# A change to a kernel

A Trainium2 kernel in raw Bass. Each change is traced through the code before it is run; then its result is given, and at the end why.

## The inputs

From the reference program:

~~~python
D_MODEL = 2048
BATCH = 1
SEQ = 256
DEPTH = 1
CHUNK = 64
HEAD_DIM = 64
D_MIX = D_MODEL
A_WIDTH = D_MIX // 4
B_WIDTH = D_MIX // 4
C_WIDTH = D_MIX // 4
D_WIDTH = D_MIX - A_WIDTH - B_WIDTH - C_WIDTH
A_HEADS = A_WIDTH // HEAD_DIM
B_HEADS = B_WIDTH // HEAD_DIM
C_HEADS = C_WIDTH // (2 * HEAD_DIM)
A_DECAY_LORA = 64
A_ICLR_LORA = 64
A_GATE_LORA = 128
B_LEFT_CHUNKS = 8
B_BAND = (B_LEFT_CHUNKS + 1) * CHUNK
REL_CLIP = 128
T5_BUCKETS = 32
T5_MAX_DIST = 128
Q_BLOCK = 128
CONV_WIDTH = 3
N_GROUPS = 4
EXPERTS_PER_GROUP = 8
N_EXPERTS = N_GROUPS * EXPERTS_PER_GROUP
TOP_K_IN_GROUP = 2
EXPERT_HIDDEN = 256
RMS_EPS = 1e-6
RWKV_GN_EPS = 64e-5
SUBLN_EPS = 1e-5
NEG_INF = -1e30
A_COLS = 3 * A_WIDTH + A_DECAY_LORA + A_ICLR_LORA + A_GATE_LORA
B_COLS = 3 * B_WIDTH
C_COLS = 3 * C_WIDTH
D_COLS = 3 * D_WIDTH
IN_COLS = A_COLS + B_COLS + C_COLS + D_COLS
kernel_name = "hybrid_parallel_heads_streaming_encoder"
~~~

The reference program's inputs, by name, type and shape:

~~~text
x: float32 [1, 256, 2048]
w_in: float32 [1, 2048, 6400]
w_out: float32 [1, 2048, 2048]
norm_mix: float32 [1, 2048]
norm_ffn: float32 [1, 2048]
norm_final: float32 [2048]
rwkv_mu: float32 [1, 1792]
rwkv_w0: float32 [1, 512]
rwkv_w2: float32 [1, 64, 512]
rwkv_a0: float32 [1, 512]
rwkv_a2: float32 [1, 64, 512]
rwkv_g2: float32 [1, 128, 512]
rwkv_k_k: float32 [1, 512]
rwkv_k_a: float32 [1, 512]
rwkv_r_k: float32 [1, 8, 64]
rwkv_gn_w: float32 [1, 512]
rwkv_gn_b: float32 [1, 512]
band_rel_bias: float32 [1, 8, 257]
t5_rel_bias: float32 [32, 4]
diff_lambda_q1: float32 [1, 64]
diff_lambda_k1: float32 [1, 64]
diff_lambda_q2: float32 [1, 64]
diff_lambda_k2: float32 [1, 64]
diff_subln_w: float32 [1, 128]
conv_w: float32 [1, 3, 512]
router_group_w: float32 [1, 2048, 4]
router_group_b: float32 [1, 4]
router_expert_w: float32 [1, 2048, 32]
router_expert_b: float32 [1, 32]
expert_w_gate: float32 [1, 32, 2048, 256]
expert_w_up: float32 [1, 32, 2048, 256]
expert_w_down: float32 [1, 32, 256, 2048]
~~~

## The kernel

This version passes the check below. Parts that the changes do not touch are left out, as marked.

~~~python
from contextlib import ExitStack
import math
import numpy as np
import concourse.bass as bass
from concourse import mybir
P = 128
SEQ, DM = 256, 2048
NM = SEQ // P
KT = DM // P
CH = 64
HD = 64
AW = DM // 4
# ... lines 13 to 15 left out
U = 256
NU_IN = IN_COLS // U
NU_OUT = DM // U
NG_IN = 4 * NU_IN
NG = 4 * (NU_IN + NU_OUT)
NA = A_COLS // U
LEAD, NHI = 3, 4
NGR, NEX, EH = 4, 8, 256
NW, NW_LATER = 10, 8
CAP = 64
NPAIR = NEX // 2
ROUNDS = SEQ // CAP
REL = 128
# ... lines 29 to 34 stand in the diff
    starts = [(-255, 15), (-90, 14), (-63, 13), (-45, 12), (-31, 11), (-22, 10), (-15, 9), (-11, 8),
              (-7, 7), (-6, 6), (-5, 5), (-4, 4), (-3, 3), (-2, 2), (-1, 1), (0, 0), (1, 17), (2, 18),
              (3, 19), (4, 20), (5, 21), (6, 22), (7, 23), (8, 24), (12, 25), (16, 26), (23, 27),
              (32, 28), (46, 29), (64, 30), (91, 31)]
    t = np.zeros((T5B, SPAN), np.float32)
    for n, (r, b) in enumerate(starts):
# ... lines 41 to 43 left out
def constants():
    i, j = np.arange(P)[:, None], np.arange(P)[None, :]
    ident = np.eye(P)
    row, col = np.arange(P)[:, None] % CH, np.arange(CH)[None, :]
    gram = np.stack([col > row, col >= row], 1)
    lev0 = (row // 2 == col // 2) & (row % 2 == 1) & (col % 2 == 0)
    levels_t = []
    b = 1
    while b < CH:
        levels_t.append(((col // (2 * b)) == (row // (2 * b))) & (col % (2 * b) >= b) & (row % (2 * b) < b))
        b *= 2
    levels_t = np.stack(levels_t, 1)
    ident64 = row == col
# ... lines 57 to 64 stand in the diff
    ALU, ACT, AX = mybir.AluOpType, mybir.ActivationFunctionType, mybir.AxisListType.X
    ctx = ExitStack()
    with ctx:
        def sb(name, shape, dt=f32):
            return ctx.enter_context(nc.sbuf_tensor(name, shape, dt))
        def sem(name):
            return ctx.enter_context(nc.semaphore(name))
        KB = 256
        parts = ((0, 32), (32, 112), (112, 192))
        arena = [sb(f"arena{lo}", [P, (up - lo) * KB]) for lo, up in parts]
        arena_base = nc.sbuf_base - parts[-1][1] * 1024
        def at_r(name, kb, *shape):
            return nc.alloc_sbuf_tensor_at(name, [P] + list(shape), f32r, offset=arena_base + int(kb * 1024))
        def at(kb, *shape):
            n = int(np.prod(shape))
            part, (lo, up) = next((a, b) for a, b in zip(arena, parts) if b[0] <= kb < b[1])
            assert kb * KB + n <= up * KB
            v = part[:, int((kb - lo) * KB):int((kb - lo) * KB) + n]
            names = " ".join(f"d{i}" for i in range(len(shape)))
            if len(shape) == 1:
                return v
            return v.rearrange(f"p ({names}) -> p {names}", **{f"d{i}": s for i, s in enumerate(shape) if i})
# ... lines 87 to 100 left out
        kk, iclr, kmod = at(138, AT, SEQ), at(142, AT, SEQ), at(146, AT, SEQ)
        bh, kh = iclr, kmod
        AR = at(150, AT, 2, SEQ)
        Gt = at(158, NM, 8, HD)
        nat = at(162, 3, NM, AW)
        biasB, biasC = at(174, 8, 3 * P), at(186, 4, 3 * P)
        NK = at(126, 2, 8, 2, 2, CH)
        X, XT = at(100, 2, 8, CH), at(104, 2, 8, CH)
        T1, CT = at(80, 2, 8, CH), at(96, 2, 8, CH)
        H2 = at(96, NM, 8, HD)
        S = [at(84, AT, 2 * HD), at(86, AT, 2 * HD)]
        Gs, Us = at(146, 8, HD), at(148, 8, HD)
        Yn, ysq = at(120, NM, 8, HD), at(124, 8, HD)
        qB, kB, vB = at(92, AT, SEQ), at(108, AT, SEQ), at(88, NM, AW)
        qC, kC, vC = at(112, AT, SEQ), at(116, AT, SEQ), at(142, NM, AW)
        EX = at(126, 2, 2, 3 * P)
        PT = at(132, 2, 3, P)
        yc, sq_junk = at(135, NM, P), at(136, P)
        Dq = at(150, 2, 3, 2, SEQ)
        Du, Dt = at(137, 2, SEQ + 2), at(139.25, 2, SEQ + 2)
        x2p = at(48, NM, KT, P)
        rw, x2b = at(176, KT, 36), [at(kb, NM, 512) for kb in (184, 188, 180)]
# ... lines 123 to 132 stand in the diff
            nonlocal o
            o += n
            return const[:, o - n:o]
        ident = cut(P)
        m_gram = cut(2 * CH)
        m_levt = cut(6 * CH).rearrange("p (l t) -> p l t", l=6)
# ... lines 139 to 145 stand in the diff
        lora = sb("lora", [P, AW])
        g2 = sb("g2", [P, AW])
        gnw, gnb = lora, g2
        xTn = [t[:, :].rearrange("p (j n) -> p j n", j=2) for t in (lora, g2)]
        hb = lora[:, :].rearrange("p (s n) -> p s n", s=2)
        th = g2[:, :].rearrange("p (s n) -> p s n", s=2)
# ... lines 152 to 158 stand in the diff
        rb = sb("rb", [P, 36])
        st = sb("st", [P, 64])
        bon = sb("bon", [P, NM, 8])
        pend = sb("pend", [P, AT, 4])
        mx, nmx, rsum, rinv = (sb(n, [P, 2, 2, 2]) for n in ("mx", "nmx", "rsum", "rinv"))
        cst = sb("cst", [P, NM, 4])
# ... lines 165 to 173 stand in the diff
        rt = sb("rt", [P, NM, 16])
        keys = sb("keys", [P, NM, (ROUNDS * NGR + 1) * NPAIR])
        ovf = sb("ovf", [P, NP16 + 1])
        ovi = sb("ovi", [P, 1], i32)
        coef = sb("coef", [P, 2, 3])
        Sel = sb("Sel", [P, NM, P])
        gain_tp, gain_pt = at(178.5, KT), sb("gain_pt", [P, KT])
        SelT = sb("SelT", [P, 2, NM, P], f32r)
        ssq = sb("ssq", [P, NM, 4])
        bank = [ctx.enter_context(nc.psum_tensor(f"bank{i}", [P, 512], f32)) for i in range(8)]
        K, PJ = bank[:6], bank[6:]
        def x_bank(b):
            return (K + [PJ[1], K[0]])[b]
        rel_dram = nc.dram_tensor("rel_scratch", [8, 512], f32)
        x2_dram = nc.dram_tensor("x2_scratch", [SEQ, DM], f32)
        t5_dram = nc.dram_tensor("t5_scratch", [4, SPAN], f32)
        x_ld = [sem(f"x_ld{m}") for m in range(NM)]
        gain_ld, par_ld, par2_ld, par3_ld, const_ld = (sem(n) for n in ("gain_ld", "par_ld", "par2_ld", "par3_ld", "const_ld"))
# ... lines 192 to 194 left out
        x2_ld = [sem(f"x2_ld{n}") for n in range(3)]
        x2_st = [sem(f"x2_st{n}") for n in range(4)]
# ... lines 197 to 230 left out
        def wait_unit(eng, i, k, later):
            if later:
                eng.wait_ge(later_ld[k % NW_LATER], (i - NGR) * LAND_LATER + 16 * (k // NW_LATER + 1))
            else:
                n = i * NU_GROUP + k
                halved = n >= NW if n % NW < 4 else n % NW >= 5
                parts = n // NW + 1 + (1 if halved else 0)
                eng.wait_ge(moe_ld[n % NW], 16 * parts)
# ... lines 239 to 266 left out
        def _(sp):
            for m in range(NM):
                sp.dma_start(xs[:, m, :], x_v[m]).then_inc(x_ld[m], 16)
            def moe_unit(g, k, later=False, half=None):
                h, u = k // NUQ, k % NUQ
                dst, ld = ((wslot[k % NW_LATER], later_ld[k % NW_LATER]) if later else
                           (wslot[(g * NU_GROUP + k) % NW], moe_ld[(g * NU_GROUP + k) % NW]))
                src = (wg_v, wu_v)[u % 4 // 2][g][h][u // 4][u % 2] if u < 8 else wd_v[g][h][(u - 8) // 2][u % 2]
                if half is not None:
                    cols_ = slice(half * DM, (half + 1) * DM)
# ... lines 277 to 283 stand in the diff
                    if n >= 2:
                        sp.wait_ge(s["gran_used"], 4 * (n - 2) + 2 * half + 2)
                    dst = ring[:, n % 2, 2 * half:2 * half + 2, :].rearrange("p q c -> p (q c)")
                    if n < NU_IN:
                        dst = dst.rearrange("p (t c) -> p t c", t=KT // 2)
                        src = w_in_v[:, half * (KT // 2):(half + 1) * (KT // 2), order[n] * U:(order[n] + 1) * U]
                    else:
                        nb, kh_ = (n - NU_IN) // 2, (n - NU_IN) % 2
                        t0 = (2 * kh_ + half) * (KT // 4)
                        dst = dst.rearrange("p (t c) -> p t c", t=KT // 4)
                        src = w_out_v[:, t0:t0 + KT // 4, nb * 2 * U:(nb + 1) * 2 * U]
                    sp.dma_start(dst, src).then_inc(ring_ld[n % 2][half], 16)
                if n == NU_IN:
                    sp.wait_ge(s["sm_done"], sm_count(NBH + NCH - 1))
                    for nb in range(3):
                        sp.dma_start(x2b[nb], x_cols[:, :, nb * 512:(nb + 1) * 512]).then_inc(x2_ld[nb], 16)
                if n in (NU_IN + 4, NU_IN + 6):
                    store_x2((n - NU_IN) // 2 - 2)
                if n == NU_IN + 6:
                    sp.wait_ge(s["tx_ps"], 1)
                    sp.wait_ge(s["x2p_done"], NM)
                    sp.wait_ge(x2_st[0], 16)
                    sp.dma_start(x2b[0], x_cols[:, :, 3 * 512:4 * 512]).then_inc(x2_ld[0], 16)
                if NU_IN + 2 <= n < NU_IN + 7:
                    if n == NU_IN + 3:
                        sp.wait_ge(s["ylo_done"], YD1)
                    moe_unit(0, n - NU_IN - 2)
            sp.wait_ge(s["gran_used"], NG - 6)
            moe_unit(0, 5, half=0)
            sp.wait_ge(s["gran_used"], NG - 4)
            moe_unit(0, 5, half=1)
            for k in (8, 9):
                moe_unit(0, k, half=0)
            store_x2(2)
# ... lines 318 to 324 stand in the diff
            for half in range(2):
                for k in range(NW, NW + 4):
                    if half == 0:
                        sp.wait_ge(s["gate_half"], 2 if k < NW + 2 else 4)
                    else:
                        sp.wait_ge(s[used_up(k)], k // 2 + 1)
                    moe_unit(0, k, half=half)
            for g in range(NGR):
                for k in range(NW + 4 if g == 0 else 0, NU_GROUP if g < NGR - 1 else NU_GROUP - 4):
                    sp.wait_ge(s[used_up(k)], (g * NU_GROUP + k) // 2 + 1)
                    moe_unit(g, k)
            for st_ in range(2):
                for part in range(2):
                    for a in range(2):
                        k = NU_GROUP - 4 + 2 * st_ + a
                        sp.wait_ge(s[used_up(k)], ((NGR - 1) * NU_GROUP + k) // 2 + 1)
                        dst, src = (v.rearrange("p (k n) -> p k n", k=2)[:, :, part * 1024:part * 1024 + (512 if st_ + part == 2 else 1024)]
                                    for v in (wslot[((NGR - 1) * NU_GROUP + k) % NW], wd_v[NGR - 1][1][st_][a]))
                        sp.dma_start(dst, src).then_inc(tail_ld[st_][part], 16)
            for a in range(2):
                k = NU_GROUP - 2 + a
                dst, src = (v.rearrange("p (k n) -> p k n", k=2)[:, :, 1536:2048]
                            for v in (wslot[((NGR - 1) * NU_GROUP + k) % NW], wd_v[NGR - 1][1][1][a]))
                sp.dma_start(dst, src).then_inc(ring_ld[0][0], 16)
            sp.wait_ge(s["route_done"], 1)
            more = sp.value_load(ovi[0:1, 0:1], min_val=0, max_val=1)
            with sp.If(more):
                for n in ("low_used", "high_used"):
                    sp.wait_ge(s[n], NGR * NU_GROUP // 2 + CREDIT)
                for nb in range(4):
                    sp.wait_ge(x2_st[nb], 16)
                sp.dma_start(x2o_nat, x2_cols).then_inc(x2o_ld, 16)
                with sp.Fori(1, ROUNDS) as r:
                    with sp.Fori(0, NGR) as j:
                        for k in range(NU_GROUP):
                            sp.wait_ge(s[used_up(k)], (r * NGR + j) * (NU_GROUP // 2) + (k // 2 + 1 + CREDIT - NW_LATER // 2))
                            moe_unit(j, k, True)
            quads = more * (2 * NGR * (ROUNDS - 1)) + 2 * NGR
            for n in ("low_used", "high_used"):
                sp.wait_ge(s[n], quads * (NUQ // 2) + (CREDIT - 2))
            sp.wait_ge(s["ga_ev"], more * (8 * NGR * (ROUNDS - 1) + 4) + 8 * NGR)
            sp.dma_start(gain3, bc(A["norm_final"])).then_inc(gain3_ld, 16)
            for m in range(NM):
                for half in range(2):
                    sp.wait_ge(s[("go", "sq3_done")[m]], 2 * half + (2, 10)[m])
                    part = slice(half * 1024, (half + 1) * 1024)
                    sp.dma_start(out_v[m][:, part], x2n[:, m, part]).then_inc(out_st, 16)
            sp.wait_ge(out_st, 32 * NM)
# ... lines 373 to 375 left out
        def _(pool):
            step = Steps(pool, pool_)
            G = nc.gpsimd
            loads = [
# ... lines 380 to 384 left out
                (lora[0:64, :], A["rwkv_w2"][0]), (lora[64:128, :], A["rwkv_a2"][0]), (g2[:, :], A["rwkv_g2"][0]),
# ... lines 386 to 390 left out
            def rsqrt(t):
                pool.wait_ge(s["var_ready"], step.count.get(s["rstd_done"], 0) + 1)
                half = mhalf[:, 0:1]
                if len(t.shape) == 3:
                    half = half.unsqueeze(2)
                step(G.tensor_tensor(t, t, half.to_broadcast(list(t.shape)), ALU.pow), s["rstd_done"])
            step(G.memset(mhalf[:, :], -0.5))
            step(G.memset(zeros[:, :].bitcast(f32), 0.0), s["pool_ones"])
            step(G.memset(ones[:, :], 1.0), s["pool_ones"])
            rsqrt(st[:, 0:1])
# ... lines 401 to 406 stand in the diff
            pool.dma_start(rel_dram[:, :], relx[:, :]).then_inc(rel_st, 16)
            pool.wait_ge(s["t5_ev"], 1)
            pool.dma_start(t5_dram[:, :], t5x[:, :]).then_inc(rel_st, 16)
            pool.wait_ge(rel_st, 32)
            for m in range(NM):
# ... lines 412 to 420 left out
            for i in range(10):
                if i >= 2:
                    pool.wait_ge(s["t1_ps"], i - 1)
                step(G.tensor_tensor(CT[:, i % 2], NK[:, i % 2, :, 0, 0, :],
                                     m_levt[:, i // 2 + 1:i // 2 + 2, :].to_broadcast([P, 8, CH]), ALU.mult), s["ct_done"])
# ... lines 426 to 453 left out
            pool.dma_start(gain_pt[:, :], A["norm_ffn"].rearrange("l (p t) -> p (l t)", t=KT)).then_inc(par2_ld, 16)
            pool.dma_start(rw[:, :, 0:NGR], A["router_group_w"].rearrange("l (t p) g -> p (l t) g", t=KT)).then_inc(par2_ld, 16)
            pool.dma_start(rw[:, :, NGR:36], A["router_expert_w"].rearrange("l (t p) g -> p (l t) g", t=KT)).then_inc(par2_ld, 16)
# ... lines 457 to 469 left out
        def _(act):
            step = Steps(act, act_)
            A_ = nc.scalar.activation
            def copy(dst, src, signal=None, **kw):
                step(A_(dst, src, ACT.Copy, **kw), signal)
            act.dma_start(const[:, 0:P], A["const"][:, 0:P]).then_inc(const_ld, 16)
# ... lines 476 to 478 left out
            act.wait_ge(const_ld, 16)
# ... lines 480 to 483 left out
            act.dma_start(const[:, P:], A["const"][:, P:]).then_inc(const_ld, 16)
            act.wait_ge(gain_ld, 17)
            A_(gain1, PJ[0][:, 0:KT], ACT.Copy).then_inc(gain_ld, 1)
# ... lines 487 to 498 left out
            def evac(n):
                act.wait_ge(s["gran_used"], 4 * n + 4)
                i = (n - NA) % 6
                src = PJ[n % 2][:, :]
                if n < NA + 6:
                    if i == 0:
                        act.wait_ge(rel_st, 32)
                    dst = B_dst[i]
                elif n < NA + 12:
                    dst = C_dst[i]
                else:
                    if i == 0:
                        act.wait_ge(s["ynat_done"], 2)
                    dst = D_dst[i]
# ... lines 513 to 517 left out
            def split_hi():
# ... lines 519 to 524 left out
                if g >= NHI:
                    act.wait_ge(s["gran_used"], g - NHI + 1)
                A_(hi[:, g % NHI, :], ring[:, n % 2, q, :], ACT.Copy).then_inc(s["hi_done"], 1)
# ... lines 528 to 534 left out
            def keep(n):
                act.wait_ge(s["gran_used"], 4 * n + 4)
# ... lines 537 to 667 left out
            def square_block(nb):
                for m in range(NM):
                    act.wait_ge(s["wo_ev"], 2 * nb + m + 1)
                    cells = slice(32 * nb, 32 * nb + 32)
                    step(A_(x2p[:, m, :, cells], x2b[nb % 3][:, m, :].rearrange("p (t q) -> p t q", t=KT),
                            ACT.Square, accum_out=ssq[:, m, nb:nb + 1]), s["sq_done"])
            def rows_permuted(nb):
                for m in range(NM):
                    copy(x2p[:, m, :, 32 * nb:32 * nb + 32], x2b[nb % 3][:, m, :].rearrange("p (q t) -> p t q", t=KT), s["x2p_done"])
            def logit_rows(nb):
                act.wait_ge(s["tx_ps"], nb + 1)
                if nb >= 1:
                    act.wait_ge(s["lgm_ps"], nb)
                copy(xTn[0], PJ[0][:, :].rearrange("p (j n) -> p j n", j=2), s["txa_ev"])
            for nb in range(3):
                advance(NG_IN + 8 * (nb + 1) - pos["pe"])
                square_block(nb)
                advance(3)
                logit_rows(nb)
# ... lines 687 to 698 stand in the diff
                A_(SelT[:, par], bank[1][:, 0:2 * P].rearrange("p (m n) -> p m n", m=2),
                   ACT.Copy).then_inc(s["selT_ev"], 1)
            def y_high(q, n, dst):
                if isinstance(q, int) and q == 0:
                    act.wait_ge(x2_st[3], 16)
                A_(dst, bank[4 + n][:, :], ACT.Copy).then_inc(s["yg_hi"], 1)
            def quad(q, i, h, first=False, last=False):
                def tanh(st_):
# ... lines 707 to 709 left out
                    A_(th[:, st_, :], bank[7 if last and st_ else 2 + st_][:, 0:EH], ACT.Tanh, scale=coef[:, h, 2:3]).then_inc(s["th_done"], 1)
                def hT_copy(st_):
                    act.wait_ge(s["hT_ps"], q * 2 + (st_ + 1))
                    A_(hT[:, st_], bank[(4, 7)[st_] if last else 0][:, 0:2 * P].rearrange("p (a b) -> p a b", a=2),
                       ACT.Copy).then_inc(s["hT_ev"], 1)
# ... lines 715 to 738 left out
            with act.If(more):
                selT_copy(2 * NGR, 0)
                act.wait_ge(x2o_ld, 16)
                for m in range(NM):
                    A_(x2o[:, m], x2o_nat[:, m, :].rearrange("p (q t) -> p t q", t=KT), ACT.Copy).then_inc(s["x2o_done"], 1)
# ... lines 744 to 766 left out
        def _(pe):
            MM = nc.tensor.matmul
            def T(dst, src):
                return nc.tensor.transpose(dst, src, ident)
            pe.sem_inc(s["low_used"], CREDIT)
            pe.sem_inc(s["high_used"], CREDIT)
            pe.wait_ge(const_ld, 16)
# ... lines 774 to 779 left out
            nc.tensor.transpose(PJ[0][:, 0:KT], gain_nat, ident[0:KT, 0:KT]).then_inc(gain_ld, 1)
# ... lines 781 to 790 left out
            pe.wait_ge(s["pool_ones"], 2)
            def in_granule(n, q):
# ... lines 793 to 802 left out
                for h in range(2):
                    half = slice(h * P, (h + 1) * P)
                    for tt in range(4):
                        t = 4 * q + tt
                        if order[n] in natural:
                            pairs = [(xTr[:, a, t, half], w[:, tt, :]) for a, w in ((0, wh), (1, wh), (0, wl))]
                        else:
                            pairs = [(w[:, tt, half], xTr[:, a, t, :]) for w, a in ((wh, 0), (wh, 1), (wl, 0))]
                        for k, (a, b) in enumerate(pairs):
                            ins = MM(PJ[n % 2][:, h * U:(h + 1) * U], a, b, start=h + q + tt + k == 0,
                                     stop=h == 1 and q == 3 and tt == 3 and k == 2)
                return ins
            def out_granule(n, q):
                nb, kh_ = (n - NU_IN) // 2, (n - NU_IN) % 2
                if kh_ == 0 and q == 0 and nb >= 2:
                    pe.wait_ge(s["wo_ev"], 2 * (nb - 1))
# ... lines 819 to 822 left out
                wl = ring_r[:, n % 2, q, :].rearrange("p (t c) -> p t c", t=2)
                for m in range(NM):
                    o_, tok = K[2 * (nb % 2) + m][:, :], slice(m * P, (m + 1) * P)
                    for tt in range(2):
                        t = 8 * kh_ + 2 * q + tt
# ... lines 828 to 833 stand in the diff
                    g = pos["g"]
                    pos["g"] += 1
                    n, q = divmod(g, 4)
                    pe.wait_ge(s["lo_done"], g + 1)
                    ins = in_granule(n, q) if n < NU_IN else out_granule(n, q)
                    ins.then_inc(s["gran_used"], 1)
            granules(8)
            pe.wait_ge(const_ld, 32)
# ... lines 842 to 847 left out
            for c in range(AT):
                MM(K[c // 2][:, (c % 2) * SEQ:(c % 2 + 1) * SEQ], lora[0:64, c * P:(c + 1) * P], mA[0:64, 12, :],
                   start=True, stop=True)
                MM(K[2 + c // 2][:, (c % 2) * SEQ:(c % 2 + 1) * SEQ], lora[64:128, c * P:(c + 1) * P],
# ... lines 852 to 919 left out
            def xu(i):
# ... lines 921 to 926 left out
                for k in range(8):
                    for a in range(2):
                        x_, t_ = XT[chunk(a), e, k, :], T1[chunk(a), e, k, :]
                        o_ = (chunk(a), slice(k * CH, (k + 1) * CH))
# ... lines 931 to 1031 left out
            def values(i):
                pe.wait_ge(s["pt_ev"], i + 1)
                pt = PT[:, i % 2]
                if i < NBH:
# ... lines 1036 to 1038 left out
                    o_ = K[4 + h // 2 % 2][HD * (h % 2):HD * (h % 2) + HD, :]
# ... lines 1040 to 1042 left out
                    MM(o_[:, P:2 * P], v_[:, 1, :], pt[:, 2, :], start=False, stop=True).then_inc(s["o_ps"], 1)
# ... lines 1044 to 1073 left out
            def keep_clock(k):
                for _ in range(k):
                    MM(bank[0][:, 0:U], ident, const[:, P:P + U], start=True, stop=True)
            def rows_transpose(nb):
                if nb == 0:
                    pe.wait_ge(s["pj_evac"], NU_IN - NA)
# ... lines 1080 to 1094 stand in the diff
                    pe.wait_ge(s["rw_scaled"], 1)
                pe.wait_ge(s["txa_ev"], nb + 1)
                for j in range(4):
                    if j == 2:
# ... lines 1099 to 1105 stand in the diff
                granules(3)
                rows_transpose(nb)
                granules(1)
# ... lines 1109 to 1122 stand in the diff
                pe.wait_ge(s["sel_done"], q + 1)
                for m in range(NM):
                    ins = T(bank[1][:, m * P:(m + 1) * P], Sel[:, m, :])
                ins.then_inc(s["selT_ps"], 1)
            def coefs(hq):
                for a in range(2):
                    for m in range(NM):
                        ins = MM(bank[0][CAP * a:CAP * a + CAP, 0:3], Sel[:, m, CAP * a:CAP * a + CAP],
                                 cwr[:, m, 2 * hq + a, :], start=m == 0, stop=m == NM - 1)
                    ins.then_inc(s["coef_ps"], 1)
            def gather(b, bk, src):
                for k in range(4):
                    t = 4 * b + k
                    for m in range(NM):
                        ins = MM(bk[:, k * P:(k + 1) * P], src[:, m, t, :], Sel[:, m, :], start=m == 0, stop=m == NM - 1)
                ins.then_inc(s["ga_ps"], 1)
            def residual_first():
                for n in range(4):
                    MM(bank[n][:, :].rearrange("p (q t) -> p t q", t=KT), ident, x2p[:, 0, :, 32 * n:32 * n + 32],
                       start=True, stop=False)
            def scatter(par, m, bk, src, on_top=False):
                MM(bk[:, :], SelT[:, par, m, :], src[:, 0, :], start=not on_top, stop=False)
                MM(bk[:, :], SelT[:, par, m, :], src[:, 1, :], start=False, stop=True).then_inc(s["sct_ps"], 1)
            def quad(q, i, h, first=False, last=False, later=False):
                nxt = (h + 1) % 2
                def slot(k):
                    return unit_slot(k if later else i * NU_GROUP + k, later)
                def gate_up(st_, c):
# ... lines 1151 to 1154 left out
                    for t in range(8 * (c % 2), 8 * (c % 2) + 8):
                        if first and st_ == 0 and c == 0 and t % 4 == 0:
                            pe.wait_ge(s["ga_ev"], t // 4 + 1)
# ... lines 1158 to 1171 left out
                def down(st_, k):
# ... lines 1173 to 1212 left out
                if not first:
                    pe.wait_ge(s["ga_ev"], q * 4 + 2)
# ... lines 1215 to 1222 left out
                pe.wait_ge(s["ga_ev"], q * 4 + 4)
# ... lines 1224 to 1256 left out
                else:
# ... lines 1258 to 1262 left out
                    pe.wait_ge(s["ga_ev"], q * 4 + 5)
                    gather(2, bank[1], x2o if later else x2p)
                    down(0, 1)
                    pe.wait_ge(s["ga_ev"], q * 4 + 6)
                    hidden(1)
                    pe.wait_ge(s["ga_ev"], q * 4 + 7)
# ... lines 1269 to 1278 left out
            pe.wait_ge(s["x2p_done"], 8)
# ... lines 1280 to 1286 left out
            with pe.If(more):
# ... lines 1288 to 1294 left out
                for b in range(4):
                    if b >= 2:
                        pe.wait_ge(s["ga_ev"], 8 * NGR + b - 1)
# ... lines 1298 to 1304 left out
                pe.wait_ge(s["ga_ev"], 4 * (2 * NGR * ROUNDS + 1))
# ... lines 1306 to 1313 left out
        def _(v):
            step = Steps(v, dve)
            V = nc.vector
            TT, TS, STT = V.tensor_tensor, V.tensor_scalar, V.scalar_tensor_tensor
# ... lines 1318 to 1322 left out
            half = slice(DM // 2, DM)
# ... lines 1324 to 1327 left out
            v.wait_ge(const_ld, 16)
            v.wait_ge(s["rstd_done"], 2)
            step(TS(diag[:, 1, :], ident, st[:, 1:2], None, ALU.mult), s["diag1_done"])
            def x_low(b):
# ... lines 1332 to 1334 left out
                for j in range(2):
                    t = 2 * b + j
                    STT(xTr[:, 1, t, :], x_bank(b)[:, j * SEQ:(j + 1) * SEQ], gain1[:, t:t + 1],
                        xTr[:, 0, t, :].bitcast(f32), ALU.mult, ALU.subtract).then_inc(s["xlo_done"], 1)
            pos = {"split": 0}
            def split_lo(k):
                for _ in range(k):
# ... lines 1342 to 1345 left out
                    TT(ring_r[:, n % 2, q, :], ring[:, n % 2, q, :], hi[:, g % NHI, :].bitcast(f32),
                       ALU.subtract).then_inc(s["lo_done"], 1)
# ... lines 1348 to 1357 left out
            v.wait_ge(const_ld, 32)
# ... lines 1359 to 1603 left out
            step(TT(yTr[:, 1, 12:14, :], Dq[:, 0, 1], yTr[:, 0, 12:14, :].bitcast(f32), ALU.subtract), s["ylo_done"])
            v.wait_ge(s["yhi_done"], YD1)
            step(TT(yTr[:, 1, 14:16, :], Dq[:, 1, 1], yTr[:, 0, 14:16, :].bitcast(f32), ALU.subtract), s["ylo_done"])
            def residual(nb):
                v.wait_ge(s["gran_used"], NG_IN + 8 * (nb + 1))
                v.wait_ge(x2_ld[nb % 3], 16 * (nb // 3 + 1))
                for m in range(NM):
                    t = x2b[nb % 3][:, m, :]
                    step(TT(t, t, K[2 * (nb % 2) + m][:, :], ALU.add), s["wo_ev"])
            def logit_rows(nb):
                v.wait_ge(s["tx_ps"], nb + 1)
                if nb >= 1:
                    v.wait_ge(s["lgm_ps"], nb)
                step(V.tensor_copy(xTn[1], PJ[1][:, :].rearrange("p (j n) -> p j n", j=2)), s["txb_ev"])
            for nb in range(3):
                split_lo(NG_IN + 8 * (nb + 1) + LEAD - pos["split"])
                residual(nb)
                if nb == 0:
                    v.wait_ge(par2_ld, 16 * 6)
                    step(TT(rw, rw, gain_tp[:, :].unsqueeze(2).to_broadcast([P, KT, 36]), ALU.mult), s["rw_scaled"])
# ... lines 1624 to 1695 stand in the diff
            step(TS(ovf[:, 0:NP16], bank[5][:, 0:NP16], float(CAP), None, ALU.is_gt))
            step(V.tensor_reduce(ovf[:, NP16:NP16 + 1], ovf[:, 0:NP16], AX, ALU.max))
            step(V.tensor_copy(ovi[:, :], ovf[:, NP16:NP16 + 1]), s["route_done"])
            def coef_copy(q, par):
                v.wait_ge(s["coef_ps"], q * 2 + 2)
                TS(coef[:, par, :], bank[0][:, 0:3], 0.5, None, ALU.mult).then_inc(s["coef_half"], 1)
                v.wait_ge(s["coef_half"], q + 1)
                STT(coef[:, par, 0:2], coef[:, par, 0:2], coef[:, par, 2:3], coef[:, par, 2:3].to_broadcast([P, 2]), ALU.mult,
                    ALU.mult).then_inc(s["coef_ev"], 1)
            def add_scattered(n, m, bk, count, end=False):
                v.wait_ge(s["sct_ps"], count)
                t = x2p[:, m, :, 32 * n:32 * n + 32].rearrange("p t q -> p q t")
# ... lines 1708 to 1717 stand in the diff
            def quad(q, i, h, first=False, last=False):
                def gating(st_):
                    v.wait_ge(s["th_done"], q * 2 + (st_ + 1))
                    b = bank[7 if last and st_ else 2 + st_]
                    STT(hb[:, st_, :], th[:, st_, :], 1.0, b[:, 0:EH], ALU.add, ALU.mult).then_inc(s["h_half"], 1)
                    v.wait_ge(s["h_half"], q * 2 + (st_ + 1))
                    STT(hb[:, st_, :], hb[:, st_, :], coef[:, h, st_:st_ + 1], b[:, EH:2 * EH], ALU.mult,
# ... lines 1725 to 1729 left out
                if not last:
                    v.wait_ge(s["ga_ps"], q * 4 + 4)
# ... lines 1732 to 1741 left out
                adds(3)
                if not last:
                    coef_copy(q + 1, (h + 1) % 2)
                gating(1)
                if not last:
                    for b in range(4):
# ... lines 1748 to 1755 stand in the diff
                if q == 1:
                    v.wait_ge(s["route_done"], 1)
                    more = v.value_load(ovi[0:1, 0:1], min_val=0, max_val=1)
                quad(q, q // 2, q % 2, q == 0, q == 2 * NGR - 1)
            with v.If(more):
                select(4 * NGR)
                coef_copy(2 * NGR, 0)
                for b in range(4):
                    xg_scaled(2 * NGR, b, bank[b % 2])
# ... lines 1765 to 1773 left out
            def variance3(m):
                v.wait_ge(s["sq3_done"], 4 * (m + 1))
                step(V.tensor_reduce(st[:, m:m + 1], ssq[:, m, :], AX, ALU.add))
# ... lines 1777 to 1780 left out
            for n in range(4):
# ... lines 1782 to 1784 left out
                STT(x2n[:, 0, cols_], bank[n][:, :], st[:, 0:1], gain3[:, cols_], ALU.mult, ALU.mult).then_inc(s["go"], 1)
# ... lines 1786 to 1806 left out
~~~

## The check

Each version is built for the chip and then run in the instruction-level simulator with its race detector on. The run must end, and the outputs must be finite and agree with the reference within bounds. A version can fail by a data race, a semaphore race, a deadlock, NaN or inf, wrong values, a read of memory that it has not written, or a refusal by the build. The simulator fills memory that was never written with NaN and refuses most reads of bytes that still belong to an earlier tile. The race detector takes semaphore waits and drains, with what follows from them, as order. Queue order serves between TensorE's matmuls and transposes, except in the row-tile case below; on another engine it does not order a compute instruction's write after an earlier compute instruction's read, whatever the distance. It also counts as data races, when nothing orders them, two engines on one PSUM bank and 32-partition quadrant, reads included; two matmuls from different row tiles of one tiling mode into one bank and quadrant; and two Pool instructions in which different Q7 cores both read or both write the same 16 partitions, the cores being counted from each operand's start partition. A wait on an engine's compute instruction covers its earlier compute instructions. Most reads of SBUF or PSUM bytes last written under another tensor's name are refused, padding included.

## Change 1, to the kernel above

~~~diff
--- before.py
+++ after.py
@@ -29,6 +29,7 @@
 T5B = 32
 SPAN = SEQ + P
 NEG = -1e30
+TINY = float(np.finfo(np.float32).tiny)
 LAM_INIT = 0.8 - 0.6 * math.exp(-0.3 * 0)
 DECAY_C = math.exp(-0.5)
 def t5_onehot():
@@ -57,8 +58,9 @@
     headones = (i // HD) == (j // HD)
     before = i < j
     slot = np.broadcast_to(np.arange(1, CAP + 1), (P, CAP))
-    down = np.broadcast_to(np.arange(NEX, 0, -1), (P, NEX))
-    parts = [ident, gram.reshape(P, -1), levels_t.reshape(P, -1), lev0, ident64, headones, before, slot, down]
+    e = np.arange(NEX)
+    ahead = np.broadcast_to(np.where(e[None, :] < e[:, None], 0.0, TINY).reshape(1, -1), (P, NEX * NEX))
+    parts = [ident, gram.reshape(P, -1), levels_t.reshape(P, -1), lev0, ident64, headones, before, slot, ahead]
     return np.concatenate([np.asarray(a, np.float32) for a in parts], 1)
 def build(nc, A, out):
     f32, f32r, i32 = mybir.dt.float32, mybir.dt.float32r, mybir.dt.int32
@@ -123,10 +125,10 @@
         xg, yg = at(176, KT, P), at_r("yg", 184, 2, 2, 512)
         yg2, sq_dump, x2n, gain3 = at_r("yg2", 160, 2, 2, 512), at(144, 512), at(112, NM, DM), at(176, DM)
         x2z = at(128, DM)
-        e32 = at(178.75, NM, NGR, NEX)
+        e32, diff = at(182, NM, NGR, NEX), at(182.25, NM, NEX, NEX)
         x2o_nat, x2o = at(80, NM, DM), at(96, NM, KT, P)
         wslot = [at(kb, KT * U) for kb in (64, 112, 128, 144, 160, 16, 0, 32, 80, 96)]
-        NCONST = 2 * CH + 8 * CH + 3 * P + CAP + NEX
+        NCONST = 2 * CH + 8 * CH + 3 * P + CAP + NEX * NEX
         const = sb("const", [P, NCONST])
         o = 0
         def cut(n):
@@ -139,7 +141,7 @@
         hT = const[:, P:P + 512].rearrange("p (s k n) -> p s k n", s=2, k=2)
         m_lev0, ident64 = cut(CH), cut(CH)
         headones, before, slot_ix = cut(P), cut(P), cut(CAP)
-        down8 = cut(NEX)
+        ahead = cut(NEX * NEX).rearrange("p (a b) -> p a b", a=NEX)
         mu, omu = sb("mu", [P, 14]), sb("omu", [P, 14])
         w0h, a0h = sb("w0h", [P, AT]), sb("a0h", [P, AT])
         k_k, k_a, ok_a, r_k = sb("k_k", [P, AT]), sb("k_a", [P, AT]), sb("ok_a", [P, AT]), sb("r_k", [P, AT])
@@ -152,7 +154,7 @@
         cw = sb("cw", [P, 3, AT])
         lam = sb("lam", [P, 8])
         subw = sb("subw", [P, 2 * HD])
-        ones = sb("ones", [P, P])
+        ones, before_b = (sb(n, [P, P], mybir.dt.bfloat16) for n in ("ones", "before_b"))
         mhalf = sb("mhalf", [P, 1])
         zeros = sb("zeros", [P, P], f32r)
         t5t = sb("t5t", [T5B, 4])
@@ -165,9 +167,9 @@
         lg = sb("lg", [P, NM, 36])
         goh = sb("goh", [P, NM, NGR])
         NP16 = NGR * NPAIR
-        pm = sb("pm", [P, NM, NP16])
+        pm = sb("pm", [P, NM, NP16], mybir.dt.bfloat16)
         in_pair = sb("in_pair", [P, NM, NPAIR])
-        esel, ep, eq = (at(kb, NM, NEX) for kb in (178.5625, 178.625, 178.6875))
+        esel, ep, ahead_e, ahead_g = (at(kb, NM, n) for kb, n in ((182.75, NEX), (182.8125, NEX), (182.875, NEX), (182.9375, NGR)))
         oh, oh2 = (sb(n, [P, NM, NEX]) for n in ("oh", "oh2"))
         cwr = sb("cwr", [P, NM, NPAIR, 3])
         e_dif = sb("e_dif", [P, NM, NGR + NEX])
@@ -277,7 +279,7 @@
                     dst, src = dst[:, cols_], src[:, cols_]
                 sp.dma_start(dst, src).then_inc(ld, 16)
             def store_x2(nb):
-                sp.wait_ge(s["wo_ev"], NM * (nb + 1))
+                sp.wait_ge(s["wo_ev"], NM * (nb + 1) + nb // 3)
                 sp.dma_start(x2_cols[:, :, nb * 512:(nb + 1) * 512], x2b[nb % 3]).then_inc(x2_st[nb], 16)
             for n in range(NU_IN + NU_OUT):
                 for half in range(2):
@@ -318,7 +320,7 @@
             sp.wait_ge(s["gran_used"], NG - 2)
             for k in (6, 7):
                 moe_unit(0, k, half=0)
-            sp.wait_ge(s["gran_used"], NG)
+            sp.wait_ge(s["gran_used"], NG + 1)
             for k in range(6, NW):
                 moe_unit(0, k, half=1)
             store_x2(3)
@@ -401,6 +403,8 @@
             rsqrt(st[:, 1:2])
             for dst, src in loads:
                 pool.dma_start(dst, src).then_inc(par_ld, 16)
+            pool.wait_ge(const_ld, 32)
+            step(G.tensor_copy(before_b[:, :], before), s["pool_ones"])
             pool.dma_start(rb[:, 0:NGR], bc(A["router_group_b"][0])).then_inc(par2_ld, 16)
             pool.dma_start(rb[:, NGR:36], bc(A["router_expert_b"][0])).then_inc(par2_ld, 16)
             pool.wait_ge(s["relx_done"], 3)
@@ -687,12 +691,21 @@
                 advance(1)
                 rows_permuted(nb)
             advance(NG - pos["pe"])
-            square_block(3)
-            logit_rows(3)
+            act.wait_ge(s["wo_ev"], 7)
+            step(A_(x2p[:, 0, :, 96:128], x2b[0][:, 0, :].rearrange("p (t q) -> p t q", t=KT), ACT.Square,
+                    accum_out=ssq[:, 0, 3:4]), s["sq_done"])
+            act.wait_ge(s["lgm_ps"], 3)
+            act.wait_ge(s["txb_ev"], 3)
+            for m in range(NM):
+                act.wait_ge(s["tx_ps"], 4 + m)
+                for b in range(2):
+                    A_(xTn[b][:, :, m * P:(m + 1) * P], PJ[b][:, :].rearrange("p (j n) -> p j n", j=2)[:, :, m * P:(m + 1) * P],
+                       ACT.Copy).then_inc(s["txa_ev"], 1)
+            act.wait_ge(s["sq_done"], 8)
             rows_permuted(3)
-            act.wait_ge(s["logit_dif"], 1)
+            act.wait_ge(s["logit_dif"], 2)
             step(A_(e_dif[:, :, NGR:], e_dif[:, :, NGR:], ACT.Exp), s["exp_done"])
-            act.wait_ge(s["logit_dif"], 2)
+            act.wait_ge(s["logit_dif"], 3)
             step(A_(e_dif[:, :, 0:NGR], e_dif[:, :, 0:NGR], ACT.Exp), s["exp_done"])
             def selT_copy(q, par):
                 act.wait_ge(s["selT_ps"], q + 1)
@@ -828,6 +841,8 @@
                         MM(o_, yTr[:, 0, t, tok], wh[:, tt, :], start=t == 0, stop=False)
                         MM(o_, yTr[:, 1, t, tok], wh[:, tt, :], start=False, stop=False)
                         ins = MM(o_, yTr[:, 0, t, tok], wl[:, tt, :], start=False, stop=t == KT - 1)
+                    if g == NG - 1 and m == 0:
+                        ins.then_inc(s["gran_used"], 1)
                 return ins
             def granules(k):
                 for _ in range(k):
@@ -1080,15 +1095,14 @@
                 else:
                     pe.wait_ge(s["txa_ev"], nb)
                     pe.wait_ge(s["txb_ev"], nb)
-                if nb == 3:
-                    pe.wait_ge(s["wo_ev"], 6)
-                    keep_clock(3)
                 for m in range(NM):
-                    if nb == 3 and m == 1:
-                        keep_clock(1)
                     pe.wait_ge(s["wo_ev"], 2 * nb + m + 1)
                     for j in range(4):
+                        if nb == 3 and m == 1 and j == 2:
+                            pe.wait_ge(s["wo_ev"], 9)
                         ins = T(PJ[j // 2][:, (j % 2) * SEQ + m * P:(j % 2) * SEQ + (m + 1) * P], x2b[nb % 3][:, m, j * P:(j + 1) * P])
+                    if nb == 3 and m == 0:
+                        ins.then_inc(s["tx_ps"], 1)
                 ins.then_inc(s["tx_ps"], 1)
             def logits(nb):
                 if nb == 0:
@@ -1099,7 +1113,7 @@
                         pe.wait_ge(s["txb_ev"], nb + 1)
                     for m in range(NM):
                         ins = MM(K[4 + m][:, 0:36], xTn[j // 2][:, j % 2, m * P:(m + 1) * P], rw[:, 4 * nb + j, :],
-                                 start=nb == 0 and j == 0, stop=nb == 3 and j == 3)
+                                 start=nb == 0 and j == 0, stop=False)
                 ins.then_inc(s["lgm_ps"], 1)
             granules(NG_IN + 8 - pos["g"])
             for nb in range(3):
@@ -1109,14 +1123,20 @@
                 logits(nb)
                 granules(4)
             rows_transpose(3)
-            keep_clock(2)
-            logits(3)
-            keep_clock(14)
-            pe.wait_ge(s["logit_dif"], 3)
+            for m in range(NM):
+                for j in range(4):
+                    if j % 2 == 0:
+                        pe.wait_ge(s["txa_ev"], 4 + 2 * m + j // 2)
+                    ins = MM(K[4 + m][:, 0:36], xTn[j // 2][:, j % 2, m * P:(m + 1) * P], rw[:, 12 + j, :],
+                             start=False, stop=j == 3)
+                ins.then_inc(s["lgm_ps"], 1)
+            keep_clock(7)
+            pe.wait_ge(s["logit_dif"], 1)
+            pe.wait_ge(s["pool_ones"], 3)
             R = bank[1]
-            MM(R[:, 0:NP16], before, pm[:, 0, :], start=True, stop=True)
+            MM(R[:, 0:NP16], before_b[:, :], pm[:, 0, :], start=True, stop=True)
             MM(R[:, NP16:2 * NP16], ones[:, :], pm[:, 0, :], start=True, stop=False)
-            MM(R[:, NP16:2 * NP16], before, pm[:, 1, :], start=False, stop=True).then_inc(s["rank_ps"], 1)
+            MM(R[:, NP16:2 * NP16], before_b[:, :], pm[:, 1, :], start=False, stop=True).then_inc(s["rank_ps"], 1)
             MM(bank[5][:, 0:NP16], ones[:, :], pm[:, 0, :], start=True, stop=False)
             MM(bank[5][:, 0:NP16], ones[:, :], pm[:, 1, :], start=False, stop=True).then_inc(s["total_ps"], 1)
             def sel_transpose(q):
@@ -1624,72 +1644,88 @@
                 split_lo(min(3, NG - pos["split"]))
                 logit_rows(nb)
             split_lo(NG - pos["split"])
-            residual(3)
-            logit_rows(3)
+            v.wait_ge(s["gran_used"], NG)
+            v.wait_ge(x2_ld[0], 32)
+            t = x2b[0]
+            step(TT(t[:, 0, :], t[:, 0, :], K[2][:, :], ALU.add), s["wo_ev"])
+            v.wait_ge(s["gran_used"], NG + 1)
+            for half in (slice(0, 256), slice(256, 512)):
+                step(TT(t[:, 1, half], t[:, 1, half], K[3][:, half], ALU.add), s["wo_ev"])
+            t = t[:, 1, :].rearrange("p (t q) -> p t q", t=KT)
+            step(V.tensor_tensor_reduce(x2p[:, 1, :, 96:128], t, t, 1.0, 0.0, ALU.mult, ALU.add, ssq[:, 1, 3:4]), s["sq_done"])
             rstd = st[:, 0:NM]
             v.wait_ge(s["sq_done"], 8)
             step(V.tensor_reduce(rstd, ssq[:, :, :], AX, ALU.add))
             step(TS(rstd, rstd, 1.0 / DM, 1e-6, ALU.mult, ALU.add), s["var_ready"])
             step(V.memset(keys[:, :, ROUNDS * NP16:], -1.0))
+            v.wait_ge(x2_st[2], 16)
+            v.wait_ge(s["x2p_done"], 6)
             v.wait_ge(s["rstd_done"], step.count[s["var_ready"]])
-            step(V.tensor_copy(cwr[:, :, :, 2:3],
-                               rstd.unsqueeze(2).unsqueeze(3).to_broadcast([P, NM, NPAIR, 1])))
-            v.wait_ge(s["lgm_ps"], 4)
             for m in range(NM):
+                v.wait_ge(s["lgm_ps"], 4 + m)
                 step(STT(lg[:, m, :], K[4 + m][:, 0:36], rstd[:, m:m + 1], rb[:, :], ALU.mult, ALU.add))
             def b4(t, n):
                 return t.to_broadcast([P, NM, n])
             def r(i):
                 return rt[:, :, i:i + 1]
-            def first_max(dst, val, best, n):
-                step(TT(eq[:, :, 0:n], val, b4(best, n), ALU.is_equal))
-                step(TT(eq[:, :, 0:n], eq[:, :, 0:n], down8[:, NEX - n:NEX].unsqueeze(1).to_broadcast([P, NM, n]),
-                        ALU.mult))
-                step(V.tensor_reduce(r(15), eq[:, :, 0:n], AX, ALU.max))
-                step(TT(dst, eq[:, :, 0:n], b4(r(15), n), ALU.is_equal))
+            def rank(dst, val, n):
+                d, square = diff[:, :, 0:n, 0:n], [P, NM, n, n]
+                step(TT(d, val.unsqueeze(2).to_broadcast(square), val.unsqueeze(3).to_broadcast(square), ALU.subtract))
+                step(TT(d, d, ahead[:, 0:n, 0:n].unsqueeze(1).to_broadcast(square), ALU.is_ge))
+                step(V.tensor_reduce(dst, d, AX, ALU.add))
             lgg = lg[:, :, 0:NGR]
-            step(V.tensor_reduce(r(0), lgg, AX, ALU.max))
-            first_max(goh[:, :, :], lgg, r(0), NGR)
+            rank(ahead_g, lgg, NGR)
+            step(TS(goh[:, :, :], ahead_g, 0.0, None, ALU.is_equal))
             e_all = lg[:, :, NGR:36].rearrange("p m (g e) -> p m g e", g=NGR)
             step(TT(e32[:, :, :, :], e_all, goh[:, :, :].unsqueeze(3).to_broadcast([P, NM, NGR, NEX]), ALU.mult))
             step(V.tensor_reduce(esel[:, :, :], e32[:, :, :, :].rearrange("p m g e -> p m e g"), AX, ALU.add))
-            step(V.tensor_reduce(r(1), esel[:, :, :], AX, ALU.max))
-            step(TT(e_dif[:, :, NGR:], esel[:, :, :], b4(r(1), NEX), ALU.subtract), s["logit_dif"])
-            step(TT(e_dif[:, :, 0:NGR], lgg, b4(r(0), NGR), ALU.subtract), s["logit_dif"])
-            v.wait_ge(s["exp_done"], 1)
-            epv = e_dif[:, :, NGR:]
-            step(V.tensor_reduce(r(4), epv, AX, ALU.max))
-            first_max(oh[:, :, :], epv, r(4), NEX)
-            step(STT(ep[:, :, :], oh[:, :, :], -2.0, epv, ALU.mult, ALU.add))
-            step(V.tensor_reduce(r(5), ep[:, :, :], AX, ALU.max))
-            first_max(oh2[:, :, :], ep[:, :, :], r(5), NEX)
-            step(TT(ep[:, :, :], oh[:, :, :], oh2[:, :, :], ALU.add))
-            step(V.tensor_reduce(in_pair[:, :, :], ep[:, :, :].rearrange("p m (q e) -> p m q e", e=2), AX, ALU.max))
+            rank(ahead_e, esel, NEX)
+            step(V.tensor_reduce(in_pair[:, :, :], ahead_e.rearrange("p m (q e) -> p m q e", e=2), AX, ALU.min))
+            step(TS(in_pair[:, :, :], in_pair[:, :, :], 1.5, None, ALU.is_lt))
             step(TT(pm[:, :, :].rearrange("p m (g q) -> p m g q", g=NGR),
                     goh[:, :, :].unsqueeze(3).to_broadcast([P, NM, NGR, NPAIR]),
                     in_pair[:, :, :].unsqueeze(2).to_broadcast([P, NM, NGR, NPAIR]), ALU.mult), s["logit_dif"])
-            v.wait_ge(s["exp_done"], 2)
-            step(V.tensor_reduce(r(2), e_dif[:, :, 0:NGR], AX, ALU.add))
+            step(V.tensor_reduce(r(1), esel[:, :, :], AX, ALU.max))
+            step(TT(e_dif[:, :, NGR:], esel[:, :, :], b4(r(1), NEX), ALU.subtract), s["logit_dif"])
+            step(V.tensor_reduce(r(0), lgg, AX, ALU.max))
+            step(TT(e_dif[:, :, 0:NGR], lgg, b4(r(0), NGR), ALU.subtract), s["logit_dif"])
             def select(col):
                 cols_ = slice(col, col + 2) if isinstance(col, int) else bass.ds(col, 2)
                 TT(Sel[:, :, :].rearrange("p m (a c) -> p m a c", a=2),
                    slot_ix[:, 0:CAP].unsqueeze(1).unsqueeze(1).to_broadcast([P, NM, 2, CAP]),
                    keys[:, :, cols_].unsqueeze(3).to_broadcast([P, NM, 2, CAP]),
                    ALU.is_equal).then_inc(s["sel_done"], 1)
+            def xg_scaled(q, b, bk):
+                v.wait_ge(s["ga_ps"], q * 4 + (b + 1))
+                TT(xg[:, 4 * b:4 * b + 4, :], bk[:, :].rearrange("p (t n) -> p t n", t=4),
+                   gain_pt[:, 4 * b:4 * b + 4].unsqueeze(2).to_broadcast([P, 4, P]), ALU.mult).then_inc(s["ga_ev"], 1)
             v.wait_ge(s["rank_ps"], 1)
             step(STT(keys[:, :, 0:NP16], bank[1][:, 0:2 * NP16].rearrange("p (m g) -> p m g", m=2), 1.0, pm[:, :, :],
                      ALU.add, ALU.mult), s["keys_done"])
             select(0)
+            epv = e_dif[:, :, NGR:]
+            step(TS(oh[:, :, :], ahead_e, 0.0, None, ALU.is_equal))
+            step(TS(oh2[:, :, :], ahead_e, 1.0, None, ALU.is_equal))
+            v.wait_ge(s["exp_done"], 1)
+            step(V.tensor_reduce(r(4), epv, AX, ALU.max))
+            step(TT(ep[:, :, :], oh2[:, :, :], epv, ALU.mult))
+            step(V.tensor_reduce(r(5), ep[:, :, :], AX, ALU.add))
+            v.wait_ge(s["exp_done"], 2)
+            step(V.tensor_reduce(r(2), e_dif[:, :, 0:NGR], AX, ALU.add))
+            step(TT(r(6), r(4), r(5), ALU.add))
             step(V.reciprocal(r(3), r(2)))
-            step(TT(r(6), r(4), r(5), ALU.add))
             step(V.reciprocal(r(7), r(6)))
+            xg_scaled(0, 0, bank[0])
             step(STT(r(7), r(7), 4.0, r(3), ALU.mult, ALU.mult))
             step(TT(r(8), r(4), r(7), ALU.mult))
             step(TT(r(9), r(5), r(7), ALU.mult))
             step(TT(oh[:, :, :], oh[:, :, :], b4(r(8), NEX), ALU.mult))
             step(TT(oh2[:, :, :], oh2[:, :, :], b4(r(9), NEX), ALU.mult))
+            step(V.tensor_copy(cwr[:, :, :, 2:3],
+                               rstd.unsqueeze(2).unsqueeze(3).to_broadcast([P, NM, NPAIR, 1])))
             step(TT(cwr[:, :, :, 0:2], oh[:, :, :].rearrange("p m (q e) -> p m q e", e=2),
                     oh2[:, :, :].rearrange("p m (q e) -> p m q e", e=2), ALU.add), s["cw_done"])
+            xg_scaled(0, 1, bank[1])
             for n in range(1, ROUNDS):
                 step(TS(keys[:, :, n * NP16:(n + 1) * NP16], keys[:, :, 0:NP16], -float(CAP) * n, None, ALU.add))
             v.wait_ge(s["total_ps"], 1)
@@ -1708,10 +1744,6 @@
                 dst = x2n[:, m, n * 512:(n + 1) * 512] if end else t
                 natural_ = "p (q t) -> p q t"
                 TT(dst.rearrange(natural_, t=KT) if end else dst, t, bk[:, :].rearrange(natural_, t=KT), ALU.add).then_inc(s["sct_ev"], 1)
-            def xg_scaled(q, b, bk):
-                v.wait_ge(s["ga_ps"], q * 4 + (b + 1))
-                TT(xg[:, 4 * b:4 * b + 4, :], bk[:, :].rearrange("p (t n) -> p t n", t=4),
-                   gain_pt[:, 4 * b:4 * b + 4].unsqueeze(2).to_broadcast([P, 4, P]), ALU.mult).then_inc(s["ga_ev"], 1)
             def y_low(q, n, buf):
                 v.wait_ge(s["yg_hi"], q * 4 + (n + 1))
                 TT(buf[:, 1, :], bank[4 + n][:, :], buf[:, 0, :].bitcast(f32), ALU.subtract).then_inc(s["yg_lo"], 1)
@@ -1748,8 +1780,7 @@
                         xg_scaled(q + 1, b, bank[(1, 0, 1, 1)[b]])
                 for n in range(2):
                     y_low(q, n, yg[:, n])
-            v.wait_ge(x2_st[2], 16)
-            for b in range(4):
+            for b in (2, 3):
                 xg_scaled(0, b, bank[(0, 1, 6, 7)[b]])
             coef_copy(0, 0)
             for q in range(2 * NGR):
~~~

### Trace

1. Hunks in diff order.
- `TINY` is added. `constants()` swaps `down` (8 columns) for `ahead` (64 columns).
- `e32, diff` go to 182 and 182.25 KB. `NCONST` and `cut` follow the 64 columns.
- `ones`, `before_b` and `pm` are bf16. `esel, ep, ahead_e, ahead_g` sit at 182.75 to 182.97 KB.
- SP: `store_x2` waits `NM * (nb + 1) + nb // 3`, and one wait becomes `NG + 1`.
- Pool: waits `const_ld` 32, copies `before` into `before_b`, and makes a third `pool_ones`.
- ACT: block 3 squares only m=0. It copies both `PJ` banks per m into `xTn` (`txa_ev`), and its `logit_dif` thresholds rise by one.
- PE: an extra `gran_used` at m=0 of the last granule. `rows_transpose(3)` signals `tx_ps` per m, logits of block 3 run per m, and some `keep_clock` calls go.
- DVE: block 3 residual in three adds, `tensor_tensor_reduce` for m=1, `rank` in place of `first_max`, and `xg_scaled(0, 0)` and `(0, 1)` earlier.

2. Constants. Widths are P + 2·64 + 6·64 + 64 + 64 + P + P + 64 + 64. `NCONST` = 128 + 512 + 384 + 64 + 64 = 1152, and the sum is 1152. `hT` covers P to P+512, which is gram and levels only, so `before`, `slot_ix` and `ahead` are not overlaid. Per partition `const` grows 224 bytes and `pm` shrinks 64. `ones` plus `before_b` take 512 bytes as `ones` did. The total cannot be formed from the printed lines.

3. Is the rank right? `d[a, b] = val[b] - val[a]`, compared `is_ge` with `ahead[a, b]`, which is 0 for b < a and TINY otherwise. The diagonal gives 0 >= TINY, false; an equal earlier entry counts as ahead. Rank 0 is the first maximum and rank 1 the second. `in_pair` is min rank < 1.5, true for pairs holding either. For n=4 the slice `[0:4, 0:4]` obeys the same rule. The values hold.

4. Scratch bytes. `x2b[2]` spans 180–184 KB, so `e32` (182–182.25), `diff` (to 182.75) and the four small tiles lie inside it. `v.wait_ge(x2_st[2], 16)`, `x2p_done` 6 and `sq_done` 8 precede the first write, while ACT's `tx_ps` 3 wait lies ahead of its permutation of block 2. Those close it.

5. Moved `xg_scaled(0, 0)` writes 176–178 KB over `rw` (176–178.25). PE's last `rw` read ends with `lgm_ps` 5, and DVE waited `4 + m` up to 5. `xg_scaled(0, 1)` writes 178–180, over the rest of `rw` and `gain_tp`, whose DVE reader came much earlier. Blocks 2 and 3 follow the rank reads. PE's gather waits are partly left out, so their pairing with `keys_done` on bank 1 stays unjudged.

6. `wo_ev` counts. Blocks 0–2 give 6. The m=0 add gives 7, the halves 8 and 9. `store_x2(3)` waits 8 + 1 = 9, and earlier blocks wait 2, 4, 6. PE waits 7 for m=0, 8 for m=1, and 9 before j=2, which reads columns from 256. These match.

7. `gran_used`. Before the last granule it is NG − 1; the m=0 increment makes NG and the granule's end NG + 1. DVE reads `K[2]` at NG while PE writes `K[3]`, different banks, then `K[3]` at NG + 1. The definition of `g` inside `out_granule` is in left-out lines.

8. Pool's `const_ld` 32 needs ACT's second DMA. ACT issues that before `act.wait_ge(gain_ld, 17)`, and the printed lines before it need nothing Pool does later. `ones` as bf16 now pairs with bf16 `pm`, and `before_b` likewise; 0/1 entries and counts summed in fp32 are exact. Whether another left-out matmul takes `ones` is not visible.

9. `sq_done`: ACT gives 6 + 1, DVE 1, total 8, and both explicit waits ask 8. That also orders DVE's junk write of `x2p[:, 1, :, 96:128]` before `rows_permuted(3)`. How `Steps` waits on its own signal is left out.

10. PE block 3, first m. The transposes target `PJ[j // 2][:, (j % 2) * SEQ + m * P: ...]`. For m=0 they write `PJ[0]` columns 0–127 and 256–383, and the same columns of `PJ[1]`. The last one increments `tx_ps` to 4.

11. ACT then passes `act.wait_ge(s["tx_ps"], 4 + m)` with m=0 and reads `PJ[b]...[:, :, 0:128]`, from banks 6 and 7, all four quadrants.

12. PE, second m. Its only waits are `wo_ev` 8 and, at j=2, `wo_ev` 9. Its transposes write columns 128–255 and 384–511 of the same `PJ[0]` and `PJ[1]`. Does anything hold them until ACT's m=0 reads finish? The `wo_ev` 8 and 9 increments come from DVE's adds, which wait on `gran_used` NG + 1 and its own earlier steps. None follows `txa_ev` 4 or 5. PE's first wait on `txa_ev` 4 stands after `rows_transpose(3)`. So no path leads from those ACT reads to the m=1 writes.

13. Disjoint columns do not help. The Trainium skill's page on PSUM states that a TensorE write and a ScalarE read on one bank and quadrant collide even at disjoint columns. The race detector counts the same pair. Before the change, ACT and DVE read these banks only after `tx_ps` nb + 1, raised after both m, so the overlap is new.

14. Are the two likely to meet in time as well? The DVE half-adds overlap PE's m=0 transposes, so PE can go straight to m=1 while ACT starts its m=0 copy. No wait forces another outcome.

15. Remaining places. For `xTn`, ACT's waits `lgm_ps` 3 and `txb_ev` 3 cover PE's reads and DVE's write. `txa_ev` runs 4, 5, 6, 7, matching `4 + 2 * m + j // 2`. `keep_clock(7)` writes bank 0 after DVE finished `K[0]` (`wo_ev` ≥ 7). R in bank 1 and the totals in bank 5 follow `logit_dif` 1, which DVE raises after reading `K[5]`. `logit_dif` order is pm, expert, group, and ACT waits 2 then 3. PE's m=1 logits write `K[5]` while DVE reads `K[4]`, separate banks.

16. Weighing. Arithmetic, counts and scratch reuse hold on the printed lines. The unordered pair on banks 6 and 7, PE transposes of m=1 against ACT reads of m=0, exists on every schedule and comes before the routing code. The forecast is a data race reported as a PSUM bank conflict.

Verdict before the run: it fails with a data race (chance of passing: 8 in 100).

### Result

The version failed with a data race.

~~~text
PsumBankConflict: PSUM bank conflict (core 0): PE WRITE(bank6) and the earlier Activation READ(bank6) both use PSUM bank 6, partitions 0-31, and nothing orders them: the earlier instruction is Activation instruction #311 and engine PE is only synchronized with Activation instructions through #309.
Prior Instruction I-1640 : ACT Activation wait:S[tx_ps]>=4 out=[dt.float32@lora_set:[[512, 128], [256, 2], [1, 128]]] in=[dt.float32@bank6_set:[[512, 128], [256, 2], [1, 128]], 0, 1, 0] func=ActivationFunctionType.Copy  update:S[txa_ev]++1
Current Instruction I-6164 :  PE Matmult wait:S[wo_ev]>=8 out=[dt.float32@bank6_set+128:[[512, 128], [1, 128]]] in=[dt.float32@const_set:[[1152, 128], [1, 128]], dt.float32@arena112_set+18944:[[20480, 128], [1, 128]]] start_tensor_calc=True stop_tensor_calc=True is_transpose=True tile_size=(128, 128) tile_position=(0, 0) 
~~~

## Trying a fix

Step 12 found this fault. Activation #311, `I-1640`, is the m=0 read of `bank6` (`PJ[0]`), behind `tx_ps` 4. PE's `I-6164` writes `bank6` from column 128, the first m=1 transpose, behind `wo_ev` 8 only; PE is ordered with Activation through #309. `PJ[1]` has the same gap at j=2, so each bank needs its own `txa_ev` wait.

~~~diff
--- before.py
+++ after.py
@@ -1099,6 +1099,7 @@
                     pe.wait_ge(s["wo_ev"], 2 * nb + m + 1)
                     for j in range(4):
-                        if nb == 3 and m == 1 and j == 2:
-                            pe.wait_ge(s["wo_ev"], 9)
+                        if nb == 3 and m == 1 and j % 2 == 0:
+                            pe.wait_ge(s["wo_ev"], 8 + j // 2)
+                            pe.wait_ge(s["txa_ev"], 4 + j // 2)
                         ins = T(PJ[j // 2][:, (j % 2) * SEQ + m * P:(j % 2) * SEQ + (m + 1) * P], x2b[nb % 3][:, m, j * P:(j + 1) * P])
                     if nb == 3 and m == 0:
~~~

`txa_ev` stands at 3 after block 2; the m=0 copies of `PJ[0]` and `PJ[1]` raise 4 and 5. PE now waits 4 before j=0 and 5 before j=2, so both banks are free. Those copies need only `tx_ps` 4 and earlier events, so no cycle forms, and no count or space changes. The remaining risk is a second fault hidden in the later routing code, where PE's waits around the early `xg_scaled` calls are left out. Chance of passing: 82 in 100.

The patched version failed with a semaphore race.

~~~text
SemaphoreRace: DVE (I-10762) increments semaphore 216:sq_done from 7 to 8 and is not ordered after Activation (I-1638)'s wait for it >= 7, which can be met by Activation (I-1635) (incremented it to 7) and also by this update: on hardware the wait may pass after either.
~~~

### A second try, on top of the first

The run shows the first fault gone and a second one, which it hid. ACT squares six rows in blocks 0 to 2, so its block 3 square of m=0, `I-1635`, takes `sq_done` from 6 to 7. ACT's `I-1638` waits for 7, likely inside `Steps`, which is left out. The change gave the m=1 square to DVE: `tensor_tensor_reduce`, `I-10762`, raises the same semaphore to 8. DVE comes there through `gran_used`, `x2_ld` and its own steps; ACT's `I-1635` follows only `wo_ev` 7. If DVE is first, its increment can meet the wait for 7 with the square unfinished. DVE's increment has to follow either the wait or the seven increments counted. A DVE wait for 7 before the reduce supplies the latter and keeps the split of the squares.

~~~diff
--- before.py
+++ after.py
@@ -1654,4 +1654,5 @@
                 step(TT(t[:, 1, half], t[:, 1, half], K[3][:, half], ALU.add), s["wo_ev"])
             t = t[:, 1, :].rearrange("p (t q) -> p t q", t=KT)
+            v.wait_ge(s["sq_done"], 7)
             step(V.tensor_tensor_reduce(x2p[:, 1, :, 96:128], t, t, 1.0, 0.0, ALU.mult, ALU.add, ssq[:, 1, 3:4]), s["sq_done"])
             rstd = st[:, 0:NM]
~~~

The eighth increment now follows the seven that ACT's wait counts, so it can no longer stand in for one. ACT's seventh needs only `wo_ev` 7, which DVE raised before its half adds, so no cycle forms; both waits for 8 keep their total. Of the other counters the change touches, `txa_ev`, `tx_ps`, `wo_ev`, `gran_used` and `logit_dif` have one raising engine in the printed lines. The early `xg_scaled` calls against left-out PE waits remain the main risk. Chance of passing: 82 in 100.

The patched version passed the check.

The run confirms the waits of both tries together. The first try ran the `txa_ev` waits alone, and its run reported only the second fault; the wait for 7 was not run alone. The patched version was not run on a chip. The patch cures both, giving up the overlap of m=1 transposes with ACT's m=0 copy of the same bank, and of DVE's m=1 square with ACT's. "each bank needs its own `txa_ev` wait" is too strong: one wait for 5 before m=1 covers both banks. Placing the wait for 7 inside `Steps` guessed at left-out code.

## Why change 1 failed

The deciding rule, one bank and quadrant regardless of columns, comes from the message and the Trainium skill's PSUM page. Before the change one `tx_ps` increment followed the transposes of both m, so no transpose of the block was left when ACT and DVE read.

The second rule: an increment that a wait for at least a count did not count, but that could meet it in place of one it counted, must be ordered after that wait or after the increments it counted. Before the change the printed squares all ran on ACT, so its own order protected `sq_done`. Totals that match do not supply this order once DVE raises it too.

A chip would be harmed when the transposes and the reads overlap: the page gives `PSUM_COLLISION` and wrong data for colliding readers. For the second fault, the printed lines show nothing that relies on the wait for 7 alone: between the m=0 square and its wait for 8, ACT only copies `PJ` into `xTn`. Harm from it on a chip is therefore not shown. On a chip this is not run.

The trace in hindsight. Steps 10 to 13 decided the first fault and hold. Step 14's timing is an estimate that the verdict does not need; the message rests on missing order. The second fault escaped step 9: it checked the total of 8 and left open how `Steps` waits on its own signal, and that wait for 7 is likely what the second message reports. Step 16's finding that the counts hold is therefore too wide for `sq_done`: the sum is right, the order was not. Steps 5, 7 and 8 touch left-out lines: PE's gather waits, the definition of `g`, and other uses of `ones`. The patched version leaves that code alone and passes, which speaks against those doubts for the check.

To carry over. When a semaphore is split so that a reader may start on part of a PSUM bank, check that the TensorE writes of the remaining part go to another bank or quadrant or wait for that reader, since disjoint columns in one bank and quadrant still collide. When a second engine starts to raise a semaphore, check every intermediate wait on it as well as the total.
